# A change to a kernel

A Trainium2 kernel in Tile. Each change is traced through the code before it is run; then its result is given, and at the end why.

## The inputs

From the reference program:

~~~python
D_MODEL = 2048
BATCH = 1
SEQ = 512
DEPTH = 1
DEC_BATCH = 8
DEC_SEQ = 1
PAST_LEN = 256
PAGE_SIZE = 128
M_HEADS = 4
M_DK = 128
M_DV = 256
F_HEADS = 8
F_DH = 128
D_FF = 5632
CONV_W = 3
CHUNK = 128
Q_BLOCK = 128
NORM_EPS = 1e-6
M_QK = M_HEADS * M_DK
M_V = M_HEADS * M_DV
F_W = F_HEADS * F_DH
SPLIT_SIZES = (M_QK, M_QK, M_V, M_V, M_HEADS, M_HEADS, F_W, F_W, F_W, F_HEADS, D_MODEL, D_MODEL)
SPLIT_POINTS = tuple(sum(SPLIT_SIZES[:i + 1]) for i in range(len(SPLIT_SIZES) - 1))
P_IN = sum(SPLIT_SIZES)
IDX_M_FORGET = 5
IDX_F_FORGET = 9
kernel_name = 'hybrid_mlstm_fox_convffn_adaln_step'
~~~

The reference program's inputs, by name, type and shape:

~~~text
x_prompt: float32 [1, 512, 2048]
x_sample: float32 [8, 1, 2048]
c_prompt: float32 [1, 2048]
c_sample: float32 [8, 2048]
cache_k: float32 [1, 20, 128, 8, 128]
cache_v: float32 [1, 20, 128, 8, 128]
cache_logf: float32 [1, 20, 128, 8]
page_table: int32 [8, 2]
state_C: float32 [1, 8, 4, 256, 128]
state_n: float32 [1, 8, 4, 128]
state_m: float32 [1, 8, 4]
state_conv: float32 [1, 8, 2, 5632]
w_ada: float32 [1, 2048, 12288]
b_ada: float32 [1, 12288]
norm1_w: float32 [1, 2048]
w_in: float32 [1, 2048, 10256]
b_in: float32 [1, 10256]
m_hnorm_w: float32 [1, 1024]
f_qnorm_w: float32 [1, 128]
f_knorm_w: float32 [1, 128]
w_proj_a: float32 [1, 1024, 2048]
w_proj_b: float32 [1, 1024, 2048]
w_out: float32 [1, 2048, 2048]
norm2_w: float32 [1, 2048]
w_ffn_in: float32 [1, 2048, 11264]
conv_w: float32 [1, 3, 5632]
conv_b: float32 [1, 5632]
w_ffn_out: float32 [1, 5632, 2048]
~~~

## The kernel

This version passes the check below. Parts that the changes do not touch are left out, as marked.

~~~python
from contextlib import ExitStack
import numpy as np
import concourse.bass as bass
import concourse.tile as tile
from concourse import mybir
from concourse._compat import with_exitstack
from concourse.masks import make_identity
F32 = mybir.dt.float32
F32R = mybir.dt.float32r
BF16 = mybir.dt.bfloat16
I32 = mybir.dt.int32
AF = mybir.ActivationFunctionType
ALU = mybir.AluOpType
AX = mybir.AxisListType
P = 128
DM = 2048
KC = DM // P
SEQ = 512
NS = 8
N = SEQ + NS
HN = N // 2
# ... lines 22 to 27 left out
EPS = 1e-6
NEG = -1e30
NR = 6
NPRE = 11
NPH = 2
PRE_STEPS = 2
G_WAIT = 8
C_ADA = 0
# ... lines 36 to 45 left out
class Ordered:
    def __init__(self, tc, eng):
        self.tc, self.eng = tc, eng
    def __getattr__(self, op):
        return lambda *a, **k: self.tc.keep_in_program_order(getattr(self.eng, op)(*a, **k))
@with_exitstack
def tile_hybrid_step(ctx: ExitStack, tc: tile.TileContext, I, O):
    nc = tc.nc
    S, V, G, T = nc.scalar, nc.vector, nc.gpsimd, nc.tensor
    cp = ctx.enter_context(tc.tile_pool(name="cp", bufs=1))
    cm = tc.alloc_tile_pool(name="cm", bufs=1, side="right")
    wp = ctx.enter_context(tc.tile_pool(name="wp", bufs=2))
    hp = ctx.enter_context(tc.tile_pool(name="hp", bufs=2 * KC))
    sp = ctx.enter_context(tc.tile_pool(name="sp", bufs=33))
    tp = ctx.enter_context(tc.tile_pool(name="tp", bufs=4))
    pa = ctx.enter_context(tc.tile_pool(name="pa", bufs=2, space=bass.MemoryType.PSUM))
# ... lines 62 to 64 left out
    def nm(s):
        uid[0] += 1
        return f"{s}{uid[0]}"
    def const(shape, name, dt=F32):
        return cp.tile(shape, dt, tag=name, name=name)
    def mconst(shape, name, dt=F32):
        return cm.tile(shape, dt, tag=name, name=name)
    def st(name, dt=F32):
        return sp.tile([P, 528], dt, tag="s", name=nm(name))
    def pt(name, dt=F32):
        return sp.tile([P, 528], dt, tag="p", name=nm(name), bufs=8)
    def tiny(name):
        return tp.tile([P, 32], F32, tag="tiny", name=nm(name), bufs=12)
    def mm_ps(name):
        return pm.tile([P, 512], F32, tag="mm", name=nm(name))
    def acc_ps(name):
        return pa.tile([P, 2, 512], F32, tag="acc", name=nm(name))
    def dram(shape, name):
        return dp.tile(shape, F32, tag=nm(name), name=nm(name))
    def log_exp():
        tc.keep_in_program_order(S.preload_act_table_set("natural_log_exp_and_others"))
    def z2(t):
        return t[:, :N].rearrange("p (z n) -> p z n", z=2)
    ct = st("ct")[:, :KC * 9].rearrange("p (c n) -> p c n", c=KC)
    nc.sync.dma_start(ct, I["cT"])
    cs = const([P, KC, 32], "cs")
# ... lines 91 to 101 stand in the diff
    V.tensor_copy(identb, ident)
    ones = const([P, P], "ones")
    V.memset(ones, 1.0)
    mask_m = mconst([P, P], "mask_m")
    G.memset(mask_m, 0.0)
    G.affine_select(mask_m, mask_m, pattern=[[1, P]], compare_op=ALU.is_ge, fill=NEG,
                    base=0, channel_multiplier=-1)
    mask_f = mconst([P, P], "mask_f", BF16)
    G.memset(mask_f, 0.0)
    G.affine_select(mask_f, mask_f, pattern=[[-1, P]], compare_op=ALU.is_ge, fill=NEG,
                    base=0, channel_multiplier=1)
    tri = st("tri")
    G.memset(tri[:, :SEQ], 1.0)
    G.affine_select(tri[:, :SEQ], tri[:, :SEQ], pattern=[[1, SEQ]], compare_op=ALU.is_ge, fill=0.0,
                    base=0, channel_multiplier=-1)
    sv = const([P, C_ALL], "sv")
    S.dma_start(sv, I["small"])
# ... lines 119 to 121 left out
    V.tensor_copy(onesr, ones)
    sel = mconst([P, FH], "sel", F32R)
    V.tensor_tensor(sel, ident[:, :FH], ident[:, 32:32 + FH], op=ALU.add)
    def raw_tile():
        return wp.tile([P, 1024], F32, tag="raw", name=nm("raw"), bufs=8)
# ... lines 127 to 133 left out
    def wtwo(tiles, n):
        turn[0] += 1
        wh, wl = ((more[0] if more and turn[0] % 3 == 0 else wp).tile([P, 1024], F32R, tag=t, name=nm(t))
                  for t in ("wh", "wl"))
        m = n // len(tiles)
        for e, t in enumerate(tiles):
            o = slice(e * m, (e + 1) * m)
            S.copy(wh[:, o], t[:, :m])
            V.tensor_tensor(wl[:, o], t[:, :m], wh[:, o].bitcast(F32), op=ALU.subtract)
        return wh, wl
    def wsplit(src, raw=None):
        with tc.high_priority():
            return wtwo([raw or wraw(src)], src.shape[1])
    def on(f, *a):
        return lambda: f(*a)
# ... lines 149 to 151 left out
    def due():
        calls[0] += 1
        if pending and calls[0] % calls[2] < calls[1]:
            pending.pop(0)()
    def step():
        f = bg.pop(0) if bg else None
# ... lines 158 to 162 left out
    def dense(src, xs, name, raw=None):
        acc = acc_ps(name)
        K = len(xs)
        assert src.shape[1] == K * P
        if slow:
            slow.pop(0)()
        for k0 in range(0, K, 8):
            n = min(8, K - k0)
            due()
            wh, wl = wsplit(src[:, k0 * P:(k0 + n) * P], raw)
            for k in range(k0, k0 + n):
                xh, xl = xs[k]
                o = slice((k - k0) * P, (k - k0 + 1) * P)
                for i, (a, b) in enumerate(((wh, xh), (wh, xl), (wl, xh))):
                    for z in range(2):
                        T.matmul(acc[:, z, :HN], a[:, o], b[:, z * HN:(z + 1) * HN],
                                 start=(k == 0 and i == 0), stop=(k == K - 1 and i == 2))
                step()
        return acc[:, :, :HN]
    def split(pool, tag, src, name, n=N, eng=V):
        if pool is hp:
            hi = hp.tile([P, 528], F32R, tag="hl", name=nm(name + "h"))
            lo = hp.tile([P, 528], F32R, tag="hl", name=nm(name + "l"))
        else:
            hi, lo = st(name + "h", F32R), st(name + "l", F32R)
        S.copy(hi[:, :n], src[:, :n])
        eng.tensor_tensor(lo[:, :n], src[:, :n], hi[:, :n].bitcast(F32), op=ALU.subtract)
        return hi, lo
# ... lines 191 to 196 left out
    class Pair:
# ... lines 198 to 201 left out
        def load(self, *which):
            for i, j in which:
                self.s[i, j] = wraw(self.rows[i][:, j * 1024:(j + 1) * 1024])
# ... lines 205 to 210 left out
        def total(self, n):
            if n in self.made:
                return
            self.made.append(n)
            a, b = {1: ((1, 0), (1, 1)), 2: (1, (0, 0)), 4: ((0, 1), 2), 3: ((0, 0), (1, 0))}[n]
            out = []
            for u, v in zip(self.pieces(a), self.pieces(b)):
                t = pt("sw")
                V.tensor_tensor(t[:, :512], u, v, op=ALU.add)
                out.append(t)
            self.s[n] = out
        def split(self, n):
            src = {1: (0, 0), 2: (0, 1), 4: (1, 1), 5: 1, 6: 2, 3: 4, 7: 3}[n]
            whole = None if isinstance(src, int) or self.early == 1 else self.s[src]
            halves = self.pieces(src)
            self.w[n] = wtwo(halves if whole is None else [whole], 1024)
        def product(self, n):
            if n == 1:
                self.x, self.y, self.z = acc_ps("x")[:, 0, :HN], mm_ps("y")[:, :HN], mm_ps("z")[:, :HN]
            out = {1: self.x, 6: self.x, 7: self.x, 4: self.x, 5: self.y, 3: self.y, 2: self.z}[n]
            first = n in (1, 2, 5 if self.order == ORDER else 3)
            for k in range(8):
                three_of(out, self.w[n], k * P, self.X[n][k], first and k == 0, k == 7, skip_group_check=not first)
            del self.w[n]
        def ahead(self, r):
            if self.early == 2:
                for n in {-2: (1,), -1: (2,), 0: (4,), 1: (3,)}.get(r, ()):
                    self.total(n)
            if r + self.early < 7:
                self.split(self.order[r + self.early])
            if self.early == 1:
                for n in {-1: (1,), 0: (2,), 1: (4,), 2: (3,)}.get(r, ()):
                    self.total(n)
        def take(self, n):
            steady = self.order == ORDER
            if n == 1:
                self.tt = self.temp("tt")
                S.copy(self.tt[:, :HN], self.x)
            if n == (5 if steady else 3):
                S.copy(self.tt[:, HN:N], self.y)
            if n == 5 and not steady:
                V.tensor_tensor(self.tt[:, HN:N], self.y, self.tt[:, HN:N], op=ALU.subtract)
            if n == 6:
                self.tg = self.temp("tg")
                S.copy(self.tg[:, :HN], self.x)
# ... lines 256 to 263 left out
    def run_pairs(units, early, late, start=None):
        loads = {2: {1: ((0, 0),), 2: ((1, 0), (1, 1)), 5: ((0, 1),)},
                 1: {1: ((0, 0),), 3: ((1, 0), (1, 1)), 5: ((0, 1),)}}[early]
        for t in range(-early if start is None else start, 7 * len(units) + 5):
# ... lines 268 to 275 left out
            if nxt:
                if r in loads and now:
                    nxt.load(*loads[r])
# ... lines 279 to 284 left out
    eps = const([P, 1], "eps")
    V.memset(eps, EPS)
    def rsqrt(parts, scale, out=None, add=None):
        v, r, t = pt("rv"), out or st("rr"), pt("rt")
        o = slice(parts[0][1], parts[-1][2])
        for ps, a, b in parts:
            if add is None:
                S.activation(r[:, a:b], ps, AF.Ln, scale=scale, bias=eps)
                V.tensor_scalar(v[:, a:b], ps, scale, EPS, op0=ALU.mult, op1=ALU.add)
            else:
                V.scalar_tensor_tensor(v[:, a:b], ps, scale, add[:, a:b], op0=ALU.mult, op1=ALU.add)
        if add is not None:
            S.activation(r[:, o], v[:, o], AF.Ln)
        S.activation(r[:, o], r[:, o], AF.Exp, scale=-0.5)
        V.tensor_tensor(t[:, o], r[:, o], r[:, o], op=ALU.mult)
# ... lines 300 to 314 stand in the diff
        eng.tensor_tensor(lo[:, :N], src[:, :N], hi[:, :N].bitcast(F32), op=ALU.subtract)
        return hi, lo
    def sums_r(parts):
        ps = [mm_ps("ms") for _ in range(2)]
        for z in range(2):
            for i, t in enumerate(parts):
                T.matmul(ps[z][:, :HN], onesr, t[:, z * HN:(z + 1) * HN], start=(i == 0), stop=(i == 1))
        return [(ps[z][:, :HN], z * HN, (z + 1) * HN) for z in range(2)]
    def rows_r(src, n):
        t = st("rows", F32R)
        S.mul(t[:, :SEQ], tri[:, :SEQ], 0.0)
        S.copy(t[:n, :SEQ], src)
        V.tensor_tensor(t[32:32 + n, :SEQ], src, t[:n, :SEQ].bitcast(F32), op=ALU.subtract)
        return t
    def spread(rows, i, name):
        ps = mm_ps(name)
        T.matmul(ps, sel[:, i:i + 1].to_broadcast([P, P]), rows[:, :SEQ], start=True, stop=True)
        return ps
    ada = const([P, 96, 9], "ada")
    def ada_mm(ps, steps, pinned):
        for g, (k, w, first, last) in enumerate(steps):
            ins = T.matmul(ps[32 * g:32 * g + 32, :], cs[:, k, :], w, start=first, stop=last, tile_position=(0, 32 * g))
            if pinned and g == 0:
                tc.keep_in_program_order(ins)
    def ada_out(ps, n):
        sb = cm.tile([P, 512], F32, tag="ads", name=nm("ads"))
        tc.keep_in_program_order(S.copy(sb[:, :n * P], ps[:, :n * P]))
        return sb
    def ada_turn(sb, n):
        p2 = mm_ps("adq")
# ... lines 345 to 347 left out
    def wide(c, n):
        return sv[:, c:c + n].unsqueeze(2).to_broadcast([P, n, 9])
    def ada_add_one(c0, n, ncol):
        dst = ada[:, c0:c0 + n, :]
        V.tensor_scalar(dst, dst, 1.0, None, op0=ALU.add)
        V.tensor_tensor(dst, dst, wide(ncol, n), op=ALU.mult)
    class First:
        def __init__(self):
            self.todo = [(c0, n, k) for c0, n in phases for k in range(0, KC, 4 // n)]
            self.room = {"hl": 2 * KC, "s": 33 - KC - NPRE - 5}
            self.done = 0
            self.raws = {}
        def load(self, end=KC, n_max=99):
            while self.todo and n_max:
                n_max -= 1
                c0, n, k0 = self.todo[0]
                if c0 >= end:
                    return
                tag = "hl" if self.room["hl"] - 2 * (c0 - self.done) >= 2 else "s"
                if self.room[tag] < 2:
                    return
                self.todo.pop(0)
                self.room[tag] -= 2
                w, m = n * P, 4 // n
                for which in (SC1, SH1):
                    raw = (hp, sp)[tag == "s"].tile([P, 528], F32, tag=tag, name=nm("ar"))
                    r3 = raw[:, :m * w].rearrange("p (k c) -> p k c", k=m)
                    nc.sync.dma_start(r3, I["w_ada"][k0 * P:(k0 + m) * P, which * DM + c0 * P:which * DM + c0 * P + w]
                                      .rearrange("(k p) c -> p k c", p=P))
                    for i in range(m):
                        self.raws[c0, which, k0 + i] = (r3[:, i], tag if i == m - 1 else None)
        def part(self, c0, n, s):
            w = n * P
            if s == 0:
                self.ps = mm_ps("adp")
            steps = []
            for which in (SC1, SH1):
                for k in (2 * s, 2 * s + 1):
                    t, tag = self.raws.pop((c0, which, k))
                    if tag:
                        self.room[tag] += 1
                    steps.append((k, t, s == 0, s == KC // 2 - 1))
            ada_mm(self.ps[:, :w], steps, c0 > 0)
        def finish(self, c0, n):
            t = ada_turn(ada_out(self.ps, n), n)
            for i, which in enumerate((SC1, SH1)):
                d0 = which * 16 + c0
                dst = ada[:, d0:d0 + n, :]
                tc.keep_in_program_order(V.tensor_tensor(dst, t[:, :, 2 * i, :9], wide(C_ADA + d0, n), op=ALU.add))
                V.tensor_tensor(dst, t[:, :, 2 * i + 1, :9], dst, op=ALU.add)
            ada_add_one(SC1 * 16 + c0, n, C_N1 + c0)
            self.done = c0 + n
            self.room["hl"] -= 2 * n
            self.room["s"] += n
        def steps(self, c0, n):
            return [lambda s=s: self.part(c0, n, s) for s in range(KC // 2)] + [lambda: self.finish(c0, n)]
    def ada_steps(which):
        box = []
        col0 = which * DM
        def part(k):
            if k == 0:
                box.append(mm_ps("adp"))
            raw = [[wraw(I["w_ada"][i * P:(i + 1) * P, col0 + e * 1024:col0 + (e + 1) * 1024]) for e in range(2)]
                   for i in (k, k + 1)]
            for i in (k, k + 1):
                ada_mm(box[0], [(i, raw[i - k][g // 2][:, g % 2 * 512:(g % 2 + 1) * 512], i == 0, i == KC - 1)
                                for g in range(4)], False)
            if k == KC - 2:
                box.append(ada_out(box[0], 4))
        def last():
            t = ada_turn(box[1], 4)
            c0 = which * 16
            dst = ada[:, c0:c0 + 16, :].rearrange("p (g j) i -> p j g i", g=4)
            bias = wide(C_ADA + c0, 16).rearrange("p (g j) i -> p j g i", g=4)
            for j in range(4):
                V.tensor_tensor(dst[:, j], t[:, j, :, :9], bias[:, j], op=ALU.add)
            if which == SC2:
# ... lines 425 to 436 stand in the diff
        V.tensor_scalar(dst[:, c0:c1], src[:, c0:c1], ada[:, a, 0:1], None, op0=ALU.mult)
        if 1 in halves:
# ... lines 439 to 445 stand in the diff
    def load_group():
        if groups:
            c0, j0, m = groups.pop(0)
            raw = raw_tile()
# ... lines 450 to 514 stand in the diff
            for _ in range(PRE_STEPS):
                first.load()
            if j % m == 0:
# ... lines 518 to 541 stand in the diff
        wi[0] += 1
        if i < NPRE:
            return z2(pre[i]), pre[i], i
        return dense(I["w_in"][i], h, name), st(name), i
    NPG = 2
    ptb = mconst([P, NS * NPG], "ptb", I32)
    S.dma_start(ptb, I["page_table"].partition_broadcast(P))
    io = mconst([P, 1], "io", I32)
    tc.keep_in_program_order(G.iota(io, pattern=[[0, 1]], base=0, channel_multiplier=1))
    iof = mconst([P, 1], "iof")
    V.tensor_copy(iof, io)
    ptf = mconst([P, NS * NPG], "ptf")
    V.tensor_copy(ptf, ptb)
    V.tensor_scalar(ptf, ptf, float(P), iof, op0=ALU.mult, op1=ALU.add)
    idx_l = mconst([P, NS * NPG], "idx_l", I32)
    V.tensor_copy(idx_l, ptf)
    idx_h = []
    for e in range(2):
        t = mconst([P, NS * NPG], f"idxf{e}")
        V.tensor_scalar(t, ptf, 2.0, float(e), op0=ALU.mult, op1=ALU.add)
        ti = mconst([P, NS * NPG], f"idx{e}", I32)
        V.tensor_copy(ti, t)
        idx_h.append(ti)
    def gather(dst, src, idx):
        return G.indirect_dma_start(dst, None, src, bass.IndirectOffsetOnAxis(ap=idx, axis=0))
    lfg = mconst([P, NS * NPG, FH], "lfg")
    def lf_gather(i):
        tc.keep_in_program_order(gather(lfg[:, i, :], I["cache_logf"], idx_l[:, i:i + 1]))
    slow += [lambda i=i: lf_gather(i) for i in range(NS * NPG)]
    acc, gt, _ = w_in("gates")
    S.activation(z2(gt), acc, AF.Identity, bias=col(C_BG))
    ab, ge, gw, gq, lg = st("ab"), st("ge"), st("gw"), st("gq"), st("lg")
    S.activation(ab[:, :N], gt[:, :N], AF.Abs)
    S.activation(ge[:, :N], ab[:, :N], AF.Exp, scale=-1.0)
    V.tensor_scalar(ab[:, :N], ge[:, :N], 2.0, None, op0=ALU.add)
    S.activation(gq[:, :N], ab[:, :N], AF.Ln)
    S.activation(gq[:, :N], gq[:, :N], AF.Exp, scale=-1.0)
# ... lines 579 to 589 left out
    lt = mconst([P, NB, 40], "lt")
    aT = mconst([P, NB, MH], "aT")
    m0 = mconst([MH, NS], "m0")
    S.dma_start(m0, I["state_m"])
    n0 = mconst([P, MH, NS], "n0")
    S.dma_start(n0, I["state_n"])
    lfm = mconst([MH, NS], "lfm")
    V.tensor_copy(lfm, lg[32:32 + MH, SEQ:N])
    igs = mconst([MH, NS], "igs")
    V.tensor_copy(igs, gt[:MH, SEQ:N])
    lfx = mconst([FH, NS], "lfx")
    V.tensor_copy(lfx, lg[64:72, SEQ:N])
    msr = mconst([MH, NS], "msr")
    scr = mconst([MH, 3, NS], "scr")
    scb = mconst([P, MH, 3, NS], "scb")
    R = {}
    def g_turn():
        ps = mm_ps("ltp")
# ... lines 608 to 610 left out
    def g_cumsum():
        psf = mm_ps("F")
# ... lines 613 to 629 left out
        S.activation(m, m, AF.Exp, scale=-1.0)
# ... lines 631 to 636 left out
        ps = mm_ps("aTp")
# ... lines 638 to 642 left out
        V.tensor_tensor(msr, igs, lfm, op=ALU.subtract)
        V.tensor_tensor(msr, msr, m0, op=ALU.max)
        V.tensor_tensor(msr, msr, lfm, op=ALU.add)
# ... lines 646 to 652 left out
        ps = mm_ps("scb")
# ... lines 654 to 662 left out
    def m_proj(kind):
        acc, t, n = w_in("m" + kind)
# ... lines 665 to 693 left out
        ps = mm_ps("ST")
# ... lines 695 to 700 left out
        hi = st("dh", F32R)
        lo = hi[:, 256:] if w <= 256 else st("dl", F32R)
# ... lines 703 to 706 left out
        ps = mm_ps("qkt")
# ... lines 708 to 733 left out
        ps = mm_ps("vtp")
# ... lines 735 to 788 left out
        V.tensor_tensor(rd, rd, pse, op=ALU.max)
        S.activation(rd, rd, AF.Square, scale=EPS ** 0.5)
# ... lines 791 to 803 left out
        ps = mm_ps("ktp")
# ... lines 805 to 810 left out
        ps = mm_ps("Cp")
# ... lines 812 to 817 left out
    def m_tokens(H):
# ... lines 819 to 826 left out
        sq = [pt("sq") for _ in range(2)]
# ... lines 828 to 830 left out
        H.sq = parts_r(sq[0], V)
# ... lines 832 to 858 left out
    def w_gate(j, which):
        i = 1 + 24 + 24 + which * KC + j
        acc = dense(I["w_in"][i], h, "gate")
        sg = st("sgm")
        S.activation(z2(sg), acc, AF.Sigmoid, bias=col(C_BIN + i - 1))
# ... lines 864 to 880 left out
        V.tensor_tensor(b11, b11, b12, op=ALU.subtract)
        V.tensor_tensor(b12, b22, b12, op=ALU.subtract)
# ... lines 883 to 894 left out
    class GatePair(Pair):
# ... lines 896 to 906 left out
        def out(self, e):
            g = self.gates[e]
            parts = (self.tt[:, :HN], self.tg[:, :HN]) if e == 0 else (self.tg[:, HN:N], self.tt[:, HN:N])
# ... lines 910 to 935 left out
    class ValuePair(GatePair):
# ... lines 937 to 940 left out
        def out(self, e):
            hh = self.heads[e]
            parts = (self.tt[:, :HN], self.tg[:, :HN]) if e == 0 else (self.tg[:, HN:N], self.tt[:, HN:N])
# ... lines 944 to 966 left out
    for j in range(KC):
# ... lines 968 to 973 left out
        acc = dense(I["w_pa"][j], ya, "pa", raw=early.pop(j, None))
# ... lines 975 to 992 left out
    T, V, S = (Ordered(tc, e) for e in (T, V, S))
# ... lines 994 to 1000 left out
    T, V, S = nc.tensor, nc.vector, nc.scalar
# ... lines 1002 to 1028 left out
    def f_norm(t, nw, out):
        parts = sums_r(out.sq)
        r, u = st("rr"), pt("rt")
        for ps, a, b in parts:
# ... lines 1033 to 1035 left out
        for ps, a, b in parts:
# ... lines 1037 to 1050 left out
    def f_square(H, t):
        sq = pt("sq")
        S.activation(sq[:, :N], t[:, :N], AF.Square)
        H.sq = parts_r(sq, V)
    def f_values(H):
        ps = mm_ps("vtp")
# ... lines 1057 to 1065 left out
    def f_scores(H, i):
        n = (i + 1) * P
        ps = mm_ps("fS")
# ... lines 1069 to 1074 left out
        sm = tiny("sm")
# ... lines 1076 to 1085 left out
        ps = mm_ps("fPT")
# ... lines 1087 to 1089 left out
        H.pt[j] = split(sp, "s", ps, "fp", w)
# ... lines 1091 to 1104 left out
    def f_proj(H, i):
        wi[0] = 25 + 3 * H.i + i
        acc, t, n = w_in("fi")
        S.activation(z2(t), acc, AF.Identity, bias=col(C_BIN + n - 1))
# ... lines 1109 to 1116 left out
        ps = mm_ps("qSt")
# ... lines 1118 to 1129 left out
    def s_scores(i):
# ... lines 1131 to 1133 left out
        for g, kp in enumerate(kps):
            v.tensor_tensor(kp[:, :512], kp[:, :512], qb[:, :512], op=ALU.mult)
            v.tensor_reduce(sc[:, g, b, e * 4:e * 4 + 4], kp[:, :512].rearrange("p (h d) -> p h d", h=4),
                            axis=AX.X, op=ALU.add)
    def s_bias():
        V.tensor_tensor(sc, sc, sbias, op=ALU.add)
    def s_softmax():
        pqk = pt("pqk")[:, :64]
        V.tensor_tensor(pqk.rearrange("p (b e h) -> p e b h", b=NS, e=2), qS, kS, op=ALU.mult)
        ps = mm_ps("sS")
# ... lines 1144 to 1146 left out
        sm = tiny("smx")
# ... lines 1148 to 1153 left out
        ps = mm_ps("sPT")
# ... lines 1155 to 1181 left out
        ps = mm_ps("sOT")
# ... lines 1183 to 1195 left out
        H.i, H.p, H.pt = hh, [], {}
# ... lines 1197 to 1263 left out
        hi, lo = yf[hh]
# ... lines 1265 to 1268 left out
    def hl_parts(pool, tag, src, n=N):
        hi, lo = (pool.tile([P, 528], F32R, tag=tag, name=nm("mf")) for _ in range(2))
# ... lines 1271 to 1275 left out
        hi, lo = mX[1][i] = parts_of(st("mf", F32R))
# ... lines 1277 to 1297 left out
        hi, lo = mX[n][i] = parts_of(t)
        S.copy(hi, f)
        V.tensor_tensor(lo, f, hi.bitcast(F32), op=ALU.subtract)
# ... lines 1301 to 1313 left out
    class AddPair(Pair):
# ... lines 1315 to 1319 left out
        def add(self, e, z, t):
            x2, a = self.x2[e], self.which * 16 + self.c + e
            c0, c1 = z * HN, min(SEQ, z * HN + HN)
# ... lines 1323 to 1348 left out
    tot = []
    class WoPair(AddPair):
        which = G1
# ... lines 1352 to 1360 left out
        def done(self, e):
# ... lines 1362 to 1365 left out
            if tot:
                sq = pt("sq")
# ... lines 1368 to 1397 left out
    for n, j in enumerate(order):
        if n == KC - 3:
            early = {c: wraw(I["w_pb"][c]) for c in order[n:]}
        if n == KC - 2:
# ... lines 1402 to 1410 left out
            cf = tc.alloc_tile_pool(name="cf", bufs=1, side="right")
# ... lines 1412 to 1418 left out
        acc = dense(I["w_pb"][j], yf, "pb", raw=early.pop(j, None))
# ... lines 1420 to 1429 left out
        V.tensor_tensor(z2(mg[j]), acc, z2(mg[j]), op=ALU.mult)
# ... lines 1431 to 1440 left out
    def products(out, parts, k0, n, xs, zs, last):
        wh, wl = parts
# ... lines 1443 to 1449 left out
    raws = {}
    def load2(u, o, e):
        raws[u, o, e] = wraw(I["w_fi"][u + o * KF][:, e * 1024:(e + 1) * 1024])
    def parts2(u, o, e):
        return wtwo([raws.pop((u, o, e))], 1024)
    def cast2(u, o, e):
        turn[0] += 1
        wh, wl = ((cf if turn[0] % 3 == 0 else wp).tile([P, 1024], F32R, tag=t, name=nm(t)) for t in ("wh", "wl"))
# ... lines 1458 to 1460 left out
    def low2(w):
        wh, wl, raw = w
        V.tensor_tensor(wl, raw, wh.bitcast(F32), op=ALU.subtract)
        return wh, wl
    T, V, S = (Ordered(tc, e) for e in (T, V, S))
# ... lines 1466 to 1484 left out
        ps = mm_ps("ms")[:, :HN]
# ... lines 1486 to 1489 left out
        W2.tot = parts_r(tot.pop(), V)
# ... lines 1491 to 1500 left out
    def form():
# ... lines 1502 to 1504 left out
        return hp.tile([P, 528], F32R, tag="hl", name=nm("bf")) if in_hp else st("bf", F32R)
# ... lines 1506 to 1527 left out
    X = {n: [None] * 8 for n in range(1, 8)}
    hb = {}
    def features(e, z, between={}):
        c0, c2 = z * HN, (z + 1) * HN
        first = (e, z) == (0, 1)
# ... lines 1533 to 1546 left out
    acc = [[[t[:, z, :HN] for z in range(2)] for t in (acc_ps("fa"), acc_ps("fg"))]]
# ... lines 1548 to 1562 left out
        acc[f][0] = None
# ... lines 1564 to 1575 left out
        acc[f] = None
        G.dma_start(dff[f], c[:, :N])
    def sums_of(*which):
        parts = [(i, xa[i][:, :HN], xa[i][:, HN:N], xa[8 + i][:, :HN], xa[8 + i][:, HN:N]) for i in which]
# ... lines 1580 to 1588 left out
        src = [{5: xa[i][:, :HN], 7: xa[i][:, HN:N], 4: xa[8 + i][:, :HN], 6: xa[8 + i][:, HN:N]}[n] for i in range(8)]
# ... lines 1590 to 1638 left out
        X[1][i], X[2][i], X[3][i] = (parts_of(hb[q]) for q in ((i, 0), (8 + i, 0), (8 + i, 1)))
# ... lines 1640 to 1694 left out
    class Whole:
# ... lines 1696 to 1703 left out
            hi, lo = (hp.tile([P, 528], F32R, tag="hl", name=nm("fe")) if i < 2 else st("fe", F32R) for _ in range(2))
# ... lines 1705 to 1707 left out
        def load(self, c):
            if c < KC:
                self.raw[c] = wraw(I["w_fo"][c][:, self.f0 * P:(self.f0 + NR) * P])
        def split(self, c):
            if c < KC:
                self.w[c] = wtwo([self.raw.pop(c)], NR * P)
# ... lines 1714 to 1718 left out
        def out(self, c):
            t = pt("fo")
            acc = self.acc.pop(c)
# ... lines 1722 to 1753 left out
    def forms_of(f0):
        fX = {n: [None] * 8 for n in range(1, 8)}
        raw, b4 = {}, []
        def load(i):
            if i < 8:
                raw[i] = [pt("fr") for _ in range(2)]
                for t, f in zip(raw[i], (f0 + i, f0 + 8 + i)):
                    nc.sync.dma_start(t[:, :N], dff[f])
        def hl(n, i):
# ... lines 1763 to 1765 left out
        def one(i):
# ... lines 1767 to 1804 left out
        steps = [on(load, 0)]
        for i in range(8):
            steps += [on(one, i), on(two, i)]
        return fX, steps + [on(one, 8)], [on(last, j) for j in range(4)]
    class FoPair(AddPair):
        which = G2
        def __init__(self, c, f0, fX):
            super().__init__([I["w_fo"][c + e][:, f0 * P:(f0 + 16) * P] for e in range(2)], fX, ORDER, 2)
            self.c, self.end = c, f0 + 16 == KF
        def x2_tile(self):
            return hp.tile([P, 528], F32, tag="hl", name=nm("x2"))
# ... lines 1816 to 1825 left out
        def after(self, r):
            if r == 7:
                self.add(1, 0, self.x)
                self.out(1)
                self.__dict__.clear()
# ... lines 1831 to 1833 left out
    def rest_of(whole, units, last):
        for c in range(5, KC - 2):
            whole.turn(c)
            if c == KC - 4:
                units[0].load((0, 0), (1, 0), (1, 1))
        units[0].load((0, 1))
        late = {-2: on(whole.turn, KC - 2), -1: on(whole.turn, KC - 1)}
        late.update({r: on(lambda r: (r == 0 and whole.out(KC - 1), last[r]()), r) for r in range(4)})
        return late
    box = {}
    def g2_load(k):
        ts = box[k] = [(pt if k % 2 else st)("ar") for _ in range(4)]
        for g, t in enumerate(ts):
            nc.sync.dma_start(t[:, :512], I["w_ada"][k * P:(k + 1) * P, G2 * DM + g * 512:G2 * DM + (g + 1) * 512])
    def g2_product(k):
        if k == 0:
            box["ps"] = mm_ps("adp")
        for i in (k, k + 1):
            ada_mm(box["ps"], [(i, t[:, :512], i == 0, i == KC - 1) for t in box.pop(i)], False)
    def g2_out():
        box["sb"] = pt("ads")
        S.copy(box["sb"][:, :512], box.pop("ps"))
    def g2_turn():
        t = ada_turn(box.pop("sb"), 4)
        c0 = G2 * 16
        dst = ada[:, c0:c0 + 16, :].rearrange("p (g j) i -> p j g i", g=4)
        bias = wide(C_ADA + c0, 16).rearrange("p (g j) i -> p j g i", g=4)
        for j in range(4):
            V.tensor_tensor(dst[:, j], t[:, j, :, :9], bias[:, j], op=ALU.add)
        negative(G2)
    g2 = {}
    for k in range(0, KC, 2):
        t = 7 * (4 + 2 * k)
        g2.update({t + 1: on(g2_load, k), t + 2: on(g2_load, k + 1), t + 5: on(g2_product, k)})
    g2.update({7 * 36: g2_out, 7 * 36 + 2: g2_turn})
    units = [FfnPair(f) for f in range(3, KF)]
    units[0].load((0, 0), (1, 0), (1, 1), (0, 1))
# ... lines 1871 to 1878 left out
    X = xa = hb = acc = units = w = None
# ... lines 1880 to 1883 left out
    cf.release()
_OUTS = {
    "yT": [P, KC, N], "kT": [P, FH, N], "vT": [P, FH, N], "lf": [FH, N],
    "Cp": [MH, P, 257], "mp": [MH, 1], "Cs": [MH, 2, P, NS, P], "ns": [P, MH, NS], "ms": [MH, NS],
    "cvp": [P, KF, 2], "cvs": [P, KF, 2, NS],
}
def _pack(inp):
    a = {k: np.asarray(v) for k, v in inp.items()}
    f = np.float32
    def mt(w):
        k, m = w.shape
        return w.reshape(k // P, P, m // P, P).transpose(2, 1, 0, 3).reshape(m // P, P, k)
    x = np.concatenate([a["x_prompt"][0], a["x_sample"][:, 0]], 0)
# ... lines 1897 to 1902 stand in the diff
    gate = np.zeros((DM, P), f)
    bg = np.zeros((P,), f)
    for dst, src, n in ((0, 3072, 4), (32, 3076, 4), (64, 6152, 8)):
        gate[:, dst:dst + n] = wi[:, src:src + n]
        bg[dst:dst + n] = bi[src:src + n]
    order = []
    for h in range(MH):
        order += [h * 128, 512 + h * 128, 1024 + h * 256, 1152 + h * 256, 2048 + h * 256, 2176 + h * 256]
    for h in range(FH):
        order += [3080 + h * 128, 4104 + h * 128, 5128 + h * 128]
    order += [6160 + j * 128 for j in range(32)]
    cols = np.concatenate([np.arange(o, o + P) for o in order])
    d["w_in"] = np.concatenate([mt(gate), mt(wi[:, cols])], 0)
# ... lines 1916 to 1922 left out
    d["small"] = np.concatenate([
# ... lines 1924 to 1934 left out
    return {k: np.ascontiguousarray(v) for k, v in d.items()}
def _unpack(o):
    y = o["yT"].transpose(2, 1, 0).reshape(N, DM)
# ... lines 1938 to 1952 left out
    return tuple(np.ascontiguousarray(t) for t in out)
def kernel(**inputs):
# ... lines 1955 to 1958 left out
    I = {k: nc.dram_tensor("in_" + k, v.shape, mybir.dt.from_np(v.dtype), kind="ExternalInput").ap()
         for k, v in arrays.items()}
    O = {k: nc.dram_tensor("out_" + k, s, F32, kind="ExternalOutput").ap() for k, s in _OUTS.items()}
    with tile.TileContext(nc) as tc:
        tile_hybrid_step(tc, I, O)
    r = _run(nc, [{"in_" + k: v for k, v in arrays.items()}], core_ids=[0])
    return _unpack({k: r.results[0]["out_" + k] for k in _OUTS})
~~~

## The check

Each version is built for the chip and then run in the instruction-level simulator with its race detector on. The run must end, and the outputs must be finite and agree with the reference within bounds. A version can fail by a data race, a semaphore race, a deadlock, NaN or inf, wrong values, a read of memory that it has not written, or a refusal by the build. The simulator fills memory that was never written with NaN and refuses most reads of bytes that still belong to an earlier tile. Tile gives a tile its slot at its first write; tiles of one tag take their slots in the order in which the code first writes them, while other ready work may be reordered; a deadlock over slots is found when the kernel is built.

## Change 1, to the kernel above

~~~diff
--- before.py
+++ after.py
@@ -91,11 +91,9 @@
     V.memset(cs, 0.0)
     S.activation(cs[:, :, :9], ct, AF.Silu)
     log_exp()
-    xs = []
-    for c in range(KC):
-        t = st("x")
-        nc.sync.dma_start(t[:, :N], I["xT"][:, c, :])
-        xs.append(t)
+    xm = mconst([P, KC, NS], "xm")
+    nc.sync.dma_start(xm, I["xS"])
+    xs = [st("x") for _ in range(KC)]
     ident = const([P, P], "ident")
     make_identity(nc, ident)
     identb = mconst([P, P], "identb", BF16)
@@ -300,15 +298,6 @@
         V.scalar_tensor_tensor(t[:, o], t[:, o], -0.5, v[:, o], op0=ALU.mult, op1=ALU.mult)
         V.scalar_tensor_tensor(r[:, o], t[:, o], 1.5, r[:, o], op0=ALU.add, op1=ALU.mult)
         return r
-    def squares(tot, src, eng=G):
-        if tot is None:
-            tot = pt("tot")
-            S.activation(tot[:, :N], src, AF.Square)
-        else:
-            sq = pt("sq")
-            S.activation(sq[:, :N], src, AF.Square)
-            eng.tensor_tensor(tot[:, :N], tot[:, :N], sq[:, :N], op=ALU.add)
-        return tot
     def parts_r(src, eng=G):
         hi, lo = pt("hi", F32R), pt("lo", F32R)
         V.tensor_copy(hi[:, :N], src[:, :N])
@@ -425,12 +414,6 @@
                 ada_add_one(c0, 16, C_N2)
         return [on(part, k) for k in range(0, KC, 2)] + [last]
     SH1, SC1, G1, SH2, SC2, G2 = range(6)
-    def modulate_first(u, c, eng):
-        a, b = SC1 * 16 + c, SH1 * 16 + c
-        V.tensor_scalar(u[:, :SEQ], u[:, :SEQ], ada[:, a, 0:1], ada[:, b, 0:1], op0=ALU.mult, op1=ALU.add)
-        V.tensor_tensor(u[:, SEQ:N], u[:, SEQ:N], ada[:, a, 1:9], op=ALU.mult)
-        V.tensor_tensor(u[:, SEQ:N], u[:, SEQ:N], ada[:, b, 1:9], op=ALU.add)
-        return split(hp, "hl", u, "h", eng=eng)
     def scaled(dst, src, c, sc, halves=(0, 1)):
         a = sc * 16 + c
         c0, c1 = halves[0] * HN, min(SEQ, halves[-1] * HN + HN)
@@ -439,7 +422,6 @@
             V.tensor_tensor(dst[:, SEQ:N], src[:, SEQ:N], ada[:, a, 1:9], op=ALU.mult)
     phases = [(c0, NPH) for c0 in range(0, KC, NPH)]
     first = First()
-    first.load(NPH, 4)
     m = 8 // NPH
     groups = [(c0, j0, min(m, NPRE - j0)) for c0, _ in phases for j0 in range(0, NPRE, m)]
     raws = []
@@ -450,65 +432,183 @@
             nc.sync.dma_start(raw[:, :m * NPH * P].rearrange("p (j c) -> p j c", j=m),
                               I["w_in"][j0:j0 + m, :, c0 * P:(c0 + NPH) * P].rearrange("j p c -> p j c"))
             raws.append((raw, m))
+    def load_x(*cs):
+        for c in cs:
+            nc.sync.dma_start(xs[c][:, :N], I["xT"][:, c, :])
+    NRAW = 2 * NPH
+    first.load(NPH, 6)
+    load_x(0, 1)
     load_group()
     first.load(NPH)
-    for _ in range(3):
-        load_group()
-    first.load()
-    tot = None
-    for c in range(KC):
-        tot = squares(tot, xs[c][:, :N], V)
-    for f in first.steps(*phases[0])[:-1]:
+    load_group()
+    load_x(2, 3)
+    first.load(NRAW, 4)
+    load_group()
+    load_x(*range(4, 10))
+    first.load(NRAW)
+    def col_of(which, c):
+        return ada[:, which * 16 + c, 0:1]
+    sq = pt("sq")
+    S.activation(sq[:, :KC * NS], xm.rearrange("p c b -> p (c b)"), AF.Square)
+    sm = tiny("sm")
+    V.tensor_reduce(sm[:, :NS], sq[:, :KC * NS].rearrange("p (c b) -> p b c", c=KC), axis=AX.X, op=ALU.add)
+    ps = mm_ps("mq")
+    T.matmul(ps[:, :NS], ones, sm[:, :NS], start=True, stop=True)
+    sq = rsqrt([(ps[:, :NS], SEQ, N)], 1.0 / DM, pt("rq"))
+    V.tensor_tensor(xm, xm, sq[:, SEQ:N].unsqueeze(1).to_broadcast([P, KC, NS]), op=ALU.mult)
+    tot = pt("tot")
+    def square(c):
+        if c == 0:
+            S.activation(tot[:, :N], xs[c][:, :N], AF.Square)
+            return
+        sq = pt("sq")
+        S.activation(sq[:, :N], xs[c][:, :N], AF.Square)
+        V.tensor_tensor(tot[:, :N], tot[:, :N], sq[:, :N], op=ALU.add)
+    h = []
+    one = slice(N, N + 2)
+    def sample_parts(c, plain):
+        u, a, b = xs[c], SC1 * 16 + c, SH1 * 16 + c
+        V.tensor_tensor(u[:, SEQ:N], xm[:, c, :], ada[:, a, 1:9], op=ALU.mult)
+        if plain:
+            V.tensor_tensor(u[:, SEQ:N], u[:, SEQ:N], ada[:, b, 1:9], op=ALU.add)
+        else:
+            V.scalar_tensor_tensor(u[:, SEQ:N], u[:, SEQ:N], col_of(SH1, c), ada[:, b, 1:9],
+                                   op0=ALU.subtract, op1=ALU.add)
+            V.tensor_copy(u[:, one], col_of(SH1, c).to_broadcast([P, 2]))
+    def raw_high(c):
+        h.append([hp.tile([P, 528], F32R, tag="hl", name=nm("h" + e)) for e in "hl"])
+        S.activation(h[c][0][:, :SEQ], xs[c][:, :SEQ], AF.Identity, scale=col_of(SC1, c))
+        sample_parts(c, False)
+        S.copy(h[c][0][:, SEQ:N + 2], xs[c][:, SEQ:N + 2])
+    def raw_low(c):
+        (hi, lo), u = h[c], xs[c]
+        V.scalar_tensor_tensor(lo[:, :SEQ], u[:, :SEQ], col_of(SC1, c), hi[:, :SEQ].bitcast(F32),
+                               op0=ALU.mult, op1=ALU.subtract)
+        V.tensor_tensor(lo[:, SEQ:N + 2], u[:, SEQ:N + 2], hi[:, SEQ:N + 2].bitcast(F32), op=ALU.subtract)
+    square(0)
+    square(1)
+    w_first = wtwo([raws.pop(0)[0]], m * NPH * P)
+    for f in first.steps(*phases[0]):
         f()
-    r1 = rsqrt(sums_r(parts_r(tot, V)), 1.0 / DM)
-    w_first = wtwo([raws.pop(0)[0]], m * NPH * P)
-    h = []
-    def normed(c0, n):
-        for c in range(c0, c0 + n):
-            ins = V.tensor_tensor(xs[c][:, :N], xs[c][:, :N], r1[:, :N], op=ALU.mult)
-            if c >= NPH:
-                tc.keep_in_program_order(ins)
-    def first_chunks(c0, n):
-        for c in range(c0, c0 + n):
-            h.append(modulate_first(xs[c], c, V))
-    normed(*phases[0])
-    first.finish(*phases[0])
-    first_chunks(*phases[0])
+    load_group()
+    first.load(NRAW)
+    load_x(*range(10, KC))
+    T, V, S = (Ordered(tc, e) for e in (T, V, S))
+    for c in range(NPH):
+        raw_high(c)
+    for c in range(NPH):
+        raw_low(c)
     pre = [None] * NPRE
+    shp = tiny("shp")[:, :2 * NPRE].rearrange("p (i j) -> p i j", i=2)
+    R1 = {}
+    def norm_sums():
+        hi, lo = pt("hi", F32R), pt("lo", F32R)
+        S.copy(hi[:, :N], tot[:, :N])
+        V.tensor_tensor(lo[:, :N], tot[:, :N], hi[:, :N].bitcast(F32), op=ALU.subtract)
+        R1["sums"] = hi, lo
+    def norm_logs():
+        R1["sums"] = parts = sums_r(R1["sums"])
+        R1["r"], R1["u"], R1["n"] = r, u, n = st("rr"), pt("rt"), pt("rn")
+        for ps, a, b in parts:
+            S.activation(r[:, a:b], ps, AF.Ln, scale=1.0 / DM, bias=eps)
+        S.activation(r[:, :N], r[:, :N], AF.Exp, scale=-0.5)
+        S.activation(u[:, :N], r[:, :N], AF.Square, scale=(0.5 / DM) ** 0.5)
+        S.mul(n[:, :N], r[:, :N], -1.0)
+        for ps, a, b in parts:
+            V.scalar_tensor_tensor(u[:, a:b], ps, EPS * DM, u[:, a:b], op0=ALU.add, op1=ALU.mult)
+    def norm_root():
+        V.scalar_tensor_tensor(R1["r"][:, :N], R1["u"][:, :N], 1.5, R1["n"][:, :N], op0=ALU.subtract, op1=ALU.mult)
+    def norm_x(c):
+        V.tensor_tensor(xs[c][:, :SEQ], xs[c][:, :SEQ], R1["r"][:, :SEQ], op=ALU.mult)
     def mod_x(c):
-        u, a, b = xs[c], SC1 * 16 + c, SH1 * 16 + c
-        V.tensor_scalar(u[:, :SEQ], u[:, :SEQ], ada[:, a, 0:1], ada[:, b, 0:1], op0=ALU.mult, op1=ALU.add)
-        V.tensor_tensor(u[:, SEQ:N], u[:, SEQ:N], ada[:, a, 1:9], op=ALU.mult)
-        V.tensor_tensor(u[:, SEQ:N], u[:, SEQ:N], ada[:, b, 1:9], op=ALU.add)
+        u = xs[c]
+        if c < NRAW + 2 * NPH:
+            S.activation(u[:, :SEQ], u[:, :SEQ], AF.Identity, scale=col_of(SC1, c), bias=col_of(SH1, c))
+        else:
+            V.tensor_scalar(u[:, :SEQ], u[:, :SEQ], col_of(SC1, c), col_of(SH1, c), op0=ALU.mult, op1=ALU.add)
+        sample_parts(c, True)
     def mod_high(c):
-        hi, lo = (hp.tile([P, 528], F32R, tag="hl", name=nm("h" + e)) for e in "hl")
-        S.copy(hi[:, :N], xs[c][:, :N])
-        h.append((hi, lo))
+        h.append([hp.tile([P, 528], F32R, tag="hl", name=nm("h" + e)) for e in "hl"])
+        S.copy(h[c][0][:, :N], xs[c][:, :N])
     def mod_low(c):
         hi, lo = h[c]
         V.tensor_tensor(lo[:, :N], xs[c][:, :N], hi[:, :N].bitcast(F32), op=ALU.subtract)
-    def norm_x(c):
-        V.tensor_tensor(xs[c][:, :N], xs[c][:, :N], r1[:, :N], op=ALU.mult)
+    def pre_scale(eng, j):
+        eng.tensor_tensor(pre[j][:, :SEQ], pre[j][:, :SEQ], R1["r"][:, :SEQ], op=ALU.mult)
+    def shifts():
+        V.tensor_tensor(shp[:, 0], shp[:, 0], shp[:, 1], op=ALU.add)
+    again = {}
+    def whole_sum(c):
+        hi, lo = h[c]
+        u = again[c] = pt("hu")
+        V.tensor_tensor(u[:, :N], hi[:, :N].bitcast(F32), lo[:, :N].bitcast(F32), op=ALU.add)
+        V.tensor_tensor(u[:, :SEQ], u[:, :SEQ], R1["r"][:, :SEQ], op=ALU.mult)
+    def whole_high(c):
+        S.activation(h[c][0][:, :N], again[c][:, :N], AF.Identity, bias=col_of(SH1, c))
+    def whole_low(c):
+        hi, lo = h[c]
+        V.scalar_tensor_tensor(lo[:, :N], again.pop(c)[:, :N], col_of(SH1, c), hi[:, :N].bitcast(F32),
+                               op0=ALU.add, op1=ALU.subtract)
     def next_group():
         load_group()
         if raws:
             raw, k = raws.pop(0)
             ready.append(wtwo([raw], k * NPH * P))
     ready = [w_first]
-    T, V, S = (Ordered(tc, e) for e in (T, V, S))
+    tail = None
     for i, (c0, n) in enumerate(phases):
-        todo = {1: [next_group], 4: [next_group], 8: [next_group]}
+        todo = {j: [] for j in range(NPRE)}
+        def put(j, f, *a):
+            todo[j].append(on(f, *a))
         visits, steps = {}, []
+        if tail is not None:
+            put(0, mod_low if c0 >= NRAW else raw_low, tail)
+            tail = None
+        if i == 0:
+            for j, c in ((0, 2), (0, 3), (4, 4), (5, 5), (6, 6), (6, 7), (7, 8), (7, 9)):
+                put(j, square, c)
+        if i == 1:
+            for j, c in ((0, 10), (2, 11), (2, 12), (3, 13), (3, 14), (5, 15)):
+                put(j, square, c)
+            put(5, norm_sums)
+            put(6, norm_logs)
+            put(7, norm_root)
+        for j in (1, 4, 8):
+            put(j, next_group)
         if i + 1 < len(phases):
             a, b = range(c0 + n, c0 + 2 * n)
             steps = first.steps(c0 + n, n)
-            v0, v1 = {0: (3, 7), 1: (3, 6)}.get(i, (1, 4))
+            v0, v1 = {0: (3, 8), 1: (5, 8), 2: (3, 6), 3: (2, 5)}.get(i, (1, 4))
             visits = {v0: 4, v1: 4}
-            for j, f, c in ((0, norm_x, a), (2, norm_x, b), (v1 + 1, mod_x, a), (v1 + 2, mod_x, b), (9, mod_low, a),
-                            (10, mod_low, b)):
-                todo.setdefault(j, []).append(on(f, c))
-            todo[v1 + 1].append(on(mod_high, a))
-            todo[v1 + 2].append(on(mod_high, b))
+            if c0 + n < NRAW:
+                put(v1 + 1, raw_high, a)
+                put(v1 + 2, raw_high, b)
+                put(v1 + 2, raw_low, a)
+                tail = b
+            else:
+                put(8 if i == 1 else 0, norm_x, a)
+                put(8 if i == 1 else 2, norm_x, b)
+                for j, c in ((v1 + 1, a), (v1 + 2, b)):
+                    put(j, mod_x, c)
+                    put(j, mod_high, c)
+                put(max(9, v1 + 2), mod_low, a)
+                if i == 1:
+                    tail = b
+                else:
+                    put(10, mod_low, b)
+        if i == 1:
+            put(9, pre_scale, G, 1)
+        if i == 2:
+            put(0, shifts)
+            for j in range(NPRE):
+                if j not in (1, 4, 8, 10):
+                    put(j, pre_scale, V, j)
+                elif j > 1:
+                    put(j - 3, pre_scale, G, j)
+        if 3 <= i < 3 + NRAW:
+            put(3, whole_sum, i - 3)
+            put(3, whole_high, i - 3)
+            put(7, whole_low, i - 3)
         for j in range(NPRE):
             for _ in range(visits.get(j, 0)):
                 steps.pop(0)()
@@ -518,24 +618,32 @@
                 wh, wl = ready.pop(0)
             if visits and j == v1 + 1:
                 steps.pop()()
-            for f in todo.get(j, ()):
+            for f in todo[j]:
                 f()
             acc = acc_ps("pre")
-            for k in range(n):
+            kinds = ((wh, 0), (wl, 0), (wh, 1)) if j == 0 and i < 3 else ((wh, 0), (wh, 1), (wl, 0))
+            passes = [(k, e) for e in kinds for k in range(n)] if j == 0 and i < 3 else [(k, e) for k in range(n) for e in kinds]
+            more_cols = 2 if c0 < NRAW else 0
+            for q, (k, (w, e)) in enumerate(passes):
                 o = (j % m * n + k) * P
-                for e, (a, b) in enumerate(((wh, h[c0 + k][0]), (wh, h[c0 + k][1]), (wl, h[c0 + k][0]))):
-                    for z in range(2):
-                        T.matmul(acc[:, z, :HN], a[:, o:o + P], b[:, z * HN:(z + 1) * HN],
-                                 start=(k == 0 and e == 0), stop=(k == n - 1 and e == 2))
+                for z in range(2):
+                    c1 = HN + z * more_cols
+                    T.matmul(acc[:, z, :c1], w[:, o:o + P], h[c0 + k][e][:, z * HN:z * HN + c1],
+                             start=(q == 0), stop=(q == len(passes) - 1))
+            if c0 < NRAW:
+                S.copy(shp[:, i, j:j + 1], acc[:, 1, HN:HN + 1])
             acc = acc[:, :, :HN]
             if i == 0:
                 pre[j] = st("pre")
                 S.copy(z2(pre[j]), acc)
+            elif i == 2:
+                V.scalar_tensor_tensor(z2(pre[j]), acc, shp[:, 0, j:j + 1], z2(pre[j]), op0=ALU.add, op1=ALU.add)
             else:
                 V.tensor_tensor(z2(pre[j]), acc, z2(pre[j]), op=ALU.add)
         assert not steps
     T, V, S = nc.tensor, nc.vector, nc.scalar
-    xs = wh = wl = None
+    xs = xm = wh = wl = w = kinds = passes = w_first = tot = sq = None
+    R1.clear()
     wi = [0]
     def w_in(name):
         i = wi[0]
@@ -1897,6 +2005,7 @@
     c = np.concatenate([a["c_prompt"], a["c_sample"]], 0)
     d = {}
     d["xT"] = x.T.reshape(KC, P, N).transpose(1, 0, 2)
+    d["xS"] = np.ascontiguousarray(d["xT"][:, :, SEQ:])
     d["cT"] = c.T.reshape(KC, P, 9).transpose(1, 0, 2)
     d["w_ada"] = a["w_ada"][0]
     wi, bi = a["w_in"][0], a["b_in"][0]
~~~

### Trace

1. Inventory, in diff order.
- Start: `xm` (`mconst`, [P,16,8], 512 B) is loaded from the new input `xS`. The 16 `xs` tiles (tag "s") are named but no longer loaded there.
- `squares` and `modulate_first` are removed.
- Preloads: `load_x`, `NRAW = 4`, a reordered sequence of `first.load`, `load_group` and `load_x`.
- Sample columns: normalised up front through `mq` (tag "mm"), `sm` (tiny) and `rsqrt` into a "p" tile.
- Raw path: chunks 0-3 enter the products unnormalised, with two extra columns N:N+2. `shp` (tiny) takes the shift sums.
- Norm: `norm_sums`, `norm_logs` and `norm_root` run inside phase 1. `pre_scale` fixes `pre`, and `whole_*` rewrite `h[0..3]`.
- Matmul loop: 262 columns at z=1 for phases 0 and 1, and a new evacuation at i=2.
- `_pack`: `xS`.

2. Shapes. `d["xT"]` is [P,KC,N], so `xS` is [128,16,8], matching `xm`. The square is 128 columns, reduced through "p (c b) -> p b c" into 8. The matmul with `ones` gives [P,8], and `rsqrt` gets `a,b = 512,520`. `eps` is set above. The broadcast [P,16,8] of `sq[:, SEQ:N]` fits. The sample columns are then x·r.

3. Algebra of the raw phases. For prompt columns `hi+lo` is x·scale. Sample columns are xm·a + b_s − b_p, from `op0=ALU.subtract, op1=ALU.add`. Columns 520 and 521 hold b_p. After phases 0 and 1, `pre` is W(x·a) and `shp` holds W·b_p in two rows. At i=2 the evacuation adds `shp[:, 0]` to all columns: prompt gives r·W(xa)+W·b_p, and sample gives W(xm·a+b_s). Both are right provided `pre` was scaled exactly once over `:SEQ`.

4. Is each of the 11 `pre` tiles scaled once, after its phase 1 update and before its phase 2 one? j=1 is done at i=1, j=9, after its update at j=1. At i=2, j=0,2,3,5,6,7,9 are scaled on V at their own trip. j=4, 8 and 10 are scaled on G at trips 1, 5 and 7, earlier in the code than trips 4, 8 and 10. All are covered once. GpSimd touches only SBUF here, and Tile orders the cross-engine accesses.

5. Is `R1["r"]` ready? `norm_root` is at i=1, j=7. Its readers start at j=8 (`norm_x`) and j=9. Squares: 0 and 1 come before the loop, 2-9 at i=0, 10-15 at i=1 through j=5, put ahead of `norm_sums` in the same list. `norm_x` overwrites `xs[4]` only at i=1, j=8, after every square. `raw_high(2)` at i=0, j=9 follows square(2) at j=0. The Newton step: u = 0.5·r²/DM·(ps+EPS·DM), and (u−1.5)·(−r) = r(1.5−0.5vr²). Correct.

6. Schedule by hand. i=0: v0=3, v1=8. Parts run at 3 and 8, `finish` at 9 through `steps.pop()()`, ahead of `raw_high(2)`. At 10 come `raw_high(3)` and `raw_low(2)`; `raw_low(3)` is the tail at i=1, j=0. That trip orders its passes (wh,hi),(wl,hi),(wh,lo), and todo runs before the matmuls. i=1: `mod_x` 4 at 9, 5 at 10, `mod_low(4)` at `max(9,10)` = 10, tail `mod_low(5)` at i=2, since `c0 >= NRAW`. i=4: visits 1 and 4, mods at 5 and 6, lows at 9 and 10. i=7 adds no steps, and `assert not steps` holds: 8 parts and one finish are always consumed.

7. Unwritten reads in the wider matmul? At z=1 the slice is 260:522. `raw_high` writes `:512` and `512:522` of hi, and `raw_low` does the same for lo. The `xs` source columns 520:522 come from `V.tensor_copy(u[:, one], ...)`. Tiles are 528 wide. Later reads stop at N. `shp` reads `acc[:, 1, 260]`, which is column 520, written by the group.

8. PSUM. Each z has its own 512-column bank of the acc tile, with `start` at q=0 covering all its columns, so the per-bank clear that the Trainium skill's PSUM page describes hits no other group. The vector evacuations take one PSUM input each: `acc` in `z2(pre[j]), acc, shp..., z2(pre[j])`, and `ps` in `norm_logs`. That satisfies the same page's one-PSUM-input rule.

9. Is "mm" overcommitted by `mq`, two `ms`, `adp`, `adq`? The "mq" tile has its last access in the first `rsqrt`. Does a Python name that still holds it (`ps`, `R1["sums"]`) keep the slot? The passing `First` adds `n` to `room["s"]` at `finish` while list `xs` still names those chunks. By the last phase hl holds 28 h tiles plus 4 reserved, so 16 raws must lie in "s" beside 11 `pre`; that fits in 33 only if slots follow last accesses. So held names do not cost slots, and at most four of these are live at once. The `pm` depth line is left out.

10. Slots of "s": near the end of i=0, tri 1, xs 2-15 14, pre 11, raws 4: 30. At i=1 with `rr` and raws up to 6, after xs 2 and 3 are finished: 1+12+11+6+1 = 31. Later phases trade two xs for two raws. Under 33. "p": tot, sq, hi, lo, rt, rn and one more at worst, below 8.

11. hl room: 32, minus 16 for phase 0's eight loads, 16. `first.load(NRAW, 4)` leaves 8, the next call takes two loads and leaves 4. After phase 0: 4+16−4 = 16, and the remaining two loads of phase 1 leave 12. Every `raws.pop` key is loaded ahead: phase 0 has 6+2 loads, and later unlimited `first.load()` calls fill as parts free tiles. No KeyError follows.

12. Overwriting `h[0..3]` at i=3..6: are their matmuls finished? They read in phases 0 and 1 only, and Tile holds the WAR. `whole_high` gives u+b_p, `whole_low` the remainder. Sample columns become xm·a+b_s, and prompt r·x·a+b_p, as `dense` later needs. The two extra columns stay stale but unread.

13. Legality and names. F32R outputs come from `S.activation`, `S.copy` and vector ops, as in `split`. 262 columns stay below 512. Functions used are Identity, Square, Ln and Exp. Whether an unseen line still calls `squares`, `modulate_first` or `r1` cannot be read; printed users of squares write their own.

14. Weighing. No certain fault appeared. The riskiest access is the wide read `h[c0 + k][e][:, z * HN:z * HN + c1]`; it is closed by the writes of `[:, SEQ:N + 2]` in `raw_high` and `raw_low`. The remaining risk is slot order among pinned engines and the hidden pool lines. The forecast is that the version passes.

Verdict before the run: it passes the check (chance of passing: 80 in 100).

### Result

The version passed the check. It also gave the right result on a Trainium2 chip.

## Why change 1 passed

A near version read memory that it had not written, or went out of bounds:

~~~text
RuntimeError: Attempt to read data for sbuf tensor shp72_311 (id: 86) accessed memory that's partially uninitialized
~~~

From that version to this one:

~~~diff
--- before.py
+++ after.py
@@ -599,6 +599,6 @@
         if i == 1:
             put(9, pre_scale, G, 1)
-            put(10, shifts)
         if i == 2:
+            put(0, shifts)
             for j in range(NPRE):
                 if j not in (1, 4, 8, 10):
~~~

The weakest place is the order between `shifts` and the copies that fill `shp`. Each trip of phases 0 and 1 runs `for f in todo[j]: f()` first. Only after that trip's matmuls does it write one element per partition with `S.copy(shp[:, i, j:j + 1], acc[:, 1, HN:HN + 1])`. `shifts` reads both rows, all 11 columns each.

The near version had `put(10, shifts)` under `i == 1`. There `shifts` ran ahead of the copy of trip 10, so `shp[:, 1, 10]` had no writer yet. The message fits: a read of sbuf tensor `shp72_311` that is "partially uninitialized"; that column is the likely one, since the message names the tensor only.

With `put(0, shifts)` under `i == 2`, all 22 copies stand before the add in the code. `shifts` also stands before the first use of `shp[:, 0, j:j + 1]`, in the evacuation of trip 0 of phase 2. The deciding rule comes from the code's order: Tile's waits join a read to writes already traced, and cannot supply one that comes later.

The wide reads are covered too: `raw_high` and `raw_low` write columns up to `N + 2`, and the copied column 520 gets its shift from `V.tensor_copy(u[:, one], ...)`.

The trace in hindsight. Step 7 came nearest: it tested unwritten reads and closed columns 520 and 521 for `xs`, hi and lo. It followed `shp` only to its source in `acc`. Step 3 needs `shp[:, 0]` summed but never asks when `shifts` runs against the copy of trip 10, the place where the near version failed. Step 6 has the needed fact, "todo runs before the matmuls", without applying it there. One count in step 9 is false: it says "28 h tiles plus 4 reserved, so 16 raws must lie in "s"". Once `self.done` is 14 the reserve `2 * (c0 - self.done)` is 0 for the last phase, so 4 raws may lie in hl, and `room["s"]` starts at 1 and reaches 15 by then, which admits at most 14. Its conclusion stands, since even 12 raws, 11 `pre` and 16 named `xs` exceed 33. Step 9 rested on the left-out `pm` depth and an inference about slots, step 10 on upper bounds, step 13 on unseen callers; the pass settles these for this version.

To carry over. When deferred actions run at the top of a loop trip and the trip's result is stored at its end, check that an action reading a whole table of such results is queued for a trip after the one that stores its last column.
